# A change to a kernel

A Trainium2 kernel in raw Bass. Each change is traced through the code before it is run; then its result is given, and at the end why.

## The inputs

From the reference program:

~~~python
D_MODEL = 1024
BATCH = 1
SEQ = 256
DEPTH = 2
DEC_BATCH = 8
DEC_SEQ = 8
PAST_LEN = 2048
PAGE_SIZE = 128
N_META = 16
GDN_HEADS = 4
GDN_DK = 128
GDN_DV = 128
GDN_QK_W = GDN_HEADS * GDN_DK
GDN_V_W = GDN_HEADS * GDN_DV
GDN_CONV = 4
GDN_CONV_CH = 2 * GDN_QK_W + GDN_V_W
CHUNK = 64
SC_CH = D_MODEL - GDN_V_W
SC_CONV = 3
D_FF = 2816
NORM_EPS = 1e-6
L2_EPS = 1e-6
OFF_Q = 0
OFF_K = OFF_Q + GDN_QK_W
OFF_V = OFF_K + GDN_QK_W
OFF_Z = OFF_V + GDN_V_W
OFF_BETA = OFF_Z + GDN_V_W
OFF_A = OFF_BETA + GDN_HEADS
OFF_B = OFF_A + GDN_HEADS
OFF_C = OFF_B + SC_CH
OFF_H = OFF_C + SC_CH
PROJ_W = OFF_H + SC_CH
kernel_name = "hymba_gdn_shortconv_macaron_step"
_drawn_inputs = setup_inputs
def setup_inputs(seed: int = 0) -> dict:
    key = jax.random.key(seed)
    ks = jax.random.split(key, 20)
    nrm = jax.random.normal
    dt = jnp.exp(jax.random.uniform(ks[9], (DEPTH, GDN_HEADS), minval=math.log(1e-3), maxval=math.log(1e-1)))
    return {
        "x_prompt": nrm(ks[0], (BATCH, SEQ, D_MODEL), jnp.float32),
        "x_sample": nrm(ks[1], (DEC_BATCH, DEC_SEQ, D_MODEL), jnp.float32),
        "state_gdn": 0.1 * nrm(ks[2], (DEPTH, DEC_BATCH, GDN_HEADS, GDN_DK, GDN_DV), jnp.float32),
        "cache_gdn_conv": nrm(ks[3], (DEPTH, DEC_BATCH, GDN_CONV - 1, GDN_CONV_CH), jnp.float32),
        "cache_sconv": nrm(ks[4], (DEPTH, DEC_BATCH, SC_CONV - 1, SC_CH), jnp.float32),
        "meta_tokens": nrm(ks[5], (N_META, D_MODEL), jnp.float32),
        "w_in": nrm(ks[6], (DEPTH, D_MODEL, PROJ_W), jnp.float32) * D_MODEL ** -0.5,
        "w_out": nrm(ks[7], (DEPTH, D_MODEL, D_MODEL), jnp.float32) * D_MODEL ** -0.5,
        "conv_gdn": nrm(ks[8], (DEPTH, GDN_CONV, GDN_CONV_CH), jnp.float32) * GDN_CONV ** -0.5,
        "conv_sc": nrm(ks[10], (DEPTH, SC_CONV, SC_CH), jnp.float32) * SC_CONV ** -0.5,
        "a_log": jnp.log(jax.random.uniform(ks[11], (DEPTH, GDN_HEADS), minval=1.0, maxval=16.0)),
        "dt_bias": dt + jnp.log(-jnp.expm1(-dt)),
        "gdn_norm": 1.0 + 0.01 * nrm(ks[12], (DEPTH, GDN_DV), jnp.float32),
        "norm_gains": 1.0 + 0.01 * nrm(ks[13], (DEPTH, 6, D_MODEL), jnp.float32),
        "ffn1_gate": nrm(ks[14], (DEPTH, D_MODEL, D_FF), jnp.float32) * D_MODEL ** -0.5,
        "ffn1_up": nrm(ks[15], (DEPTH, D_MODEL, D_FF), jnp.float32) * D_MODEL ** -0.5,
        "ffn1_down": nrm(ks[16], (DEPTH, D_FF, D_MODEL), jnp.float32) * D_FF ** -0.5,
        "ffn2_gate": nrm(ks[17], (DEPTH, D_MODEL, D_FF), jnp.float32) * D_MODEL ** -0.5,
        "ffn2_up": nrm(ks[18], (DEPTH, D_MODEL, D_FF), jnp.float32) * D_MODEL ** -0.5,
        "ffn2_down": nrm(ks[19], (DEPTH, D_FF, D_MODEL), jnp.float32) * D_FF ** -0.5,
    }
def setup_inputs(seed=0):
    import zlib
    import numpy as np
    out = dict(_drawn_inputs(seed))
    spreads = {}
    factors = {}
    for name, (base, spread) in spreads.items():
        noise = np.random.default_rng([zlib.crc32(name.encode()), seed]).standard_normal(out[name].shape)
        drawn = base * np.exp(spread * noise) if base else spread * noise
        out[name] = jnp.asarray(drawn.astype(out[name].dtype))
    for name, factor in factors.items():
        out[name] = (out[name] * factor).astype(out[name].dtype)
    return out
~~~

## The kernel

This version passes the check below. Parts that the changes do not touch are left out, as marked.

~~~python
import itertools
from contextlib import ExitStack
import numpy as np
import concourse.bass as bass
from concourse import mybir
F32 = mybir.dt.float32
F32R = mybir.dt.float32r
ALU = mybir.AluOpType
ACT = mybir.ActivationFunctionType
P = 128
DEPTH = 2
D_MODEL = 1024
KT = D_MODEL // P
HEADS = 4
N_PROMPT, N_META = 256, 16
SEQS, SEQ_T = 8, 8
N_SAMPLE = SEQS * SEQ_T
T = N_PROMPT + N_SAMPLE + N_META
TT = 3
TP = TT * P
C_TILE = 2
META_AT = N_SAMPLE
D_FF = 2816
FT = D_FF // P
# ... lines 25 to 27 left out
EPS = 1e-6
# ... lines 29 to 47 left out
PR_IN = N_UP + N_DOWN
PR_OUT = PR_IN + 2 * N_IN
PRODUCTS = 2 * (N_UP + N_DOWN) + 2 * N_IN + 2 * N_OUT
# ... lines 51 to 57 stand in the diff
PART_KT = [(0, 3), (3, 6), (6, KT)]
# ... lines 59 to 65 stand in the diff
READ_AT, OUT_AT = 35, 49
TILES = [("qkv", n) for n in range(6)] + [("z", 0), ("qkv", 6), ("qkv", 7), ("z", 1), ("qkv", 8), ("z", 2), ("qkv", 9), ("z", 3),
                                         ("qkv", 10), ("qkv", 11)] + [("b", n) for n in range(4)]
# ... lines 69 to 81 left out
def delta_stages():
    after = {("kst",): [(("vt", C_TILE), LAG)]}
    for n, t in enumerate(ORDER):
        levels = LEVELS[t]
        after["vt", t] = []
        after["unit", t] = []
# ... lines 88 to 106 stand in the diff
        after["nv", t] = [(inverse, LAG), (read, LAG), (("vt", t), LAG)]
        after["o", t] = [(("nv", t), LAG), (("kt", t), LAG)]
        after["st", t] = [(("o", t), 0), (("kt", t), LAG)]
# ... lines 110 to 114 left out
    for half in range(2):
# ... lines 116 to 121 left out
    pairs = [(h, half) for half in range(2) for h in range(HEADS)]
    for k, (h, half) in enumerate(pairs):
# ... lines 124 to 133 left out
def mixer_steps():
# ... lines 135 to 137 left out
    slot_work = [[] for _ in range(end)]
# ... lines 139 to 146 left out
    slot_work[gates_at + 1] += [("gb", ORDER[1])]
    slot_work[gates_at + 2] += [("gb", ORDER[2]), ("table",)]
# ... lines 149 to 167 stand in the diff
        slot_work[scores_at + 2 * n + 1].append(("kk", t))
    for i in range(QKV_T + 4, tiles - 1):
# ... lines 170 to 172 left out
        at = (TILE_OF["z", n] + 1 - first) * PARTS
# ... lines 174 to 183 left out
    for n in range(READS):
        slot_work[READ_AT + n].append(("read", n))
    slot_work[OUT_AT].append(("oC",))
# ... lines 187 to 193 stand in the diff
            followers[other].append((name, lag))
    earliest = {("vt", t): silu_end + 3 for t in ORDER}
# ... lines 196 to 202 left out
    at = {}
# ... lines 204 to 238 left out
    for step in mixer_steps():
        if step[0] in EVACUATED_BY and step != ("o", C_TILE):
# ... lines 241 to 246 left out
    def __init__(self, sem, per_layer=0, by=1):
        self.sem, self.per, self.by = sem, per_layer, by
    def at(self, n, layer=0):
        return (layer * self.per + n + 1) * self.by
class Chain:
    def __init__(self, engine, sem):
        self.engine, self.sem, self.n = engine, sem, 0
    def step(self, ins):
        ins.then_inc(self.sem, 1)
        self.n += 1
        self.engine.wait_ge(self.sem, self.n)
def decoder_trunk(nc, io):
    ctx = ExitStack()
    with ctx:
        cursor = [(nc.sbuf_base + 63) // 64 * 64]
        def place(name, shape, dt, at):
            return nc.alloc_sbuf_tensor_at(name, shape, dt, offset=at)
        def region(nbytes):
            at = cursor[0]
            cursor[0] = (at + nbytes + 31) // 32 * 32
            return at
        def size(shape):
            return int(np.prod(shape[1:])) * 4
        def sb(name, shape, dt=F32):
            return place(name, shape, dt, region(size(shape)))
        def stack(at, *specs):
            out = []
            for name, shape, dt in specs:
                out.append(place(name, shape, dt, at))
                at += (size(shape) + 31) // 32 * 32
            return out, at
# ... lines 278 to 290 left out
        EPSC = sb("EPSC", [P, 2])
        HIST_G = sb("HIST_G", [P, DEPTH, QKV_T, SEQS, G_HIST])
# ... lines 293 to 308 stand in the diff
        ACCX = sb("ACCX", [P, TP])
        TMP = [sb(f"TMP{i}", [P, T]) for i in range(2)]
# ... lines 311 to 318 left out
        SSQ = sb("SSQ", [P, TT, 2 * HEADS])
        h_at = region(2 * FT * T * 4)
        (HH, HL), h_end = stack(h_at, ("HH", [P, FT, T], F32R), ("HL", [P, FT, T], F32R))
        (KTL, MI, _), e_end = stack(h_at, ("KTL", [P, TT, HEADS, P], F32), ("MI", [P, C_TILE, HEADS, P], F32),
                                    ("VSPARE", [P, HEADS, P], F32))
        (EXT,), at = stack(e_end - size([P, 2 * HEADS, G_LEN]), ("EXT", [P, QKV_T, G_LEN], F32))
        (OH, _, OL), _ = stack(at, ("OH", [P, HEADS, TP], F32R), ("OV", [P, HEADS, TP], F32),
                                  ("OL", [P, HEADS, TP], F32R))
        (QKV, UEXT, ZS, BY, QKM), at = stack(
            at, ("QKV", [P, QKV_T, TP], F32), ("UEXT", [P, 4, S_LEN], F32), ("ZS", [P, HEADS, T], F32),
# ... lines 329 to 341 stand in the diff
        SQ8 = place("SQ8", [P, KT, T], F32, at - size([P, KT, T]))
        g_at = region(8 * T * 4)
# ... lines 344 to 346 left out
        (VS, CV0, CV1, RB2), at = stack(g_at, ("VS", [P, TT, HEADS, P], F32), ("CV0", [P, G_LEN], F32),
                                   ("CV1", [P, G_LEN], F32), ("RB2", [P, T], F32))
# ... lines 349 to 354 left out
        (DA, EGB, KST), at = stack(y_at, ("DA", [P, TT, HEADS, P], F32), ("EGB", [P, HEADS, P], F32),
                                   ("KST", [P, HEADS, P], F32))
# ... lines 357 to 362 left out
        XB = {0: XM0[:, :, :], 1: XM1[:, :, :], 2: EGB[:, :, :]}
        NVP = DA
        PS = ctx.enter_context(nc.psum_tensor("PS", [P, 8, 512], F32))
        GROUP_ORDER, LEFT_PSUM, N_EVAC = delta_groups()
        GROUP_INDEX = {name: n for n, name in enumerate(GROUP_ORDER)}
        def sig(name, per, by=1):
            return Signal(ctx.enter_context(nc.semaphore(name)), per, by)
        def sem(name):
            return ctx.enter_context(nc.semaphore(name))
# ... lines 372 to 386 left out
        gate_scaled, up_scaled, silu_done, h_full, h_hi, h_lo = (
            sig(n, 2 * FT) for n in ("gate_scaled", "up_scaled", "silu_done", "h_full", "h_hi", "h_lo"))
        hist_set = sig("hist_set", 1)
# ... lines 390 to 396 stand in the diff
        seq_read, seq_keys, seq_out = sig("seq_read", 1), sig("seq_keys", 1), sig("seq_out", 1)
        new_hist, qk_hist = sig("new_hist", 2), sig("qk_hist", 1)
        key_norm, seq_copied = sig("key_norm", 1), sig("seq_copied", 1)
        small = sig("small", 1 + TT)
        to_act, to_dve = sig("to_act", 3 + TT), sig("to_dve", 1 + TT)
# ... lines 402 to 408 stand in the diff
        kst_zero = sig("kst_zero", 1)
        seq_spread = sig("seq_spread", 2 * HEADS)
# ... lines 411 to 416 left out
        def mask(name, width=P):
            return MK[:, MASKS.index(name), 0:width]
# ... lines 419 to 428 left out
        def heads_bank(name):
            return PS[:, 5 + GROUP_INDEX[name] % 3, :].rearrange("p (h n) -> p h n", h=HEADS)
# ... lines 431 to 443 stand in the diff
        P16 = PS[:, 4, 0:48].rearrange("p (t c) -> p t c", t=TT)
        CUM = PS[:, 5 + GROUP_INDEX["cum",] % 3, :]
# ... lines 446 to 452 stand in the diff
        (BETA, G, GC, EG, NEG_EG, KTS, EL, NK, CK, WQ, RO, T0, T1, T2, T3, T4) = (TOK[:, i, :, :] for i in range(16))
        def qT(cols):
# ... lines 455 to 459 left out
        def tcols(t):
            return slice(t * P, (t + 1) * P)
# ... lines 462 to 472 left out
        STEPS = mixer_steps()
# ... lines 474 to 476 left out
        NTH = {step: sum(other[0] == step[0] for other in STEPS[:n]) for n, step in enumerate(STEPS)}
        SEQ_NAMES = [name for name in GROUP_ORDER if name[0] == "sn"]
        SEQ_BUF = [SB0, SB1]
        def quad(n):
# ... lines 481 to 487 stand in the diff
            return (layer * CHUNKS + c) % SLOTS
        def loads_before(layer, c, half):
# ... lines 490 to 507 left out
        def silu_of(kind, n, layer):
            return act_out.at(SILUS.index((kind, n)), layer)
# ... lines 510 to 514 left out
        def _(sp):
# ... lines 516 to 523 left out
            def load_half(layer, c, half):
                slot, cols = slot_of(layer, c), piece(c, half)
# ... lines 526 to 578 left out
        def _(pool):
# ... lines 580 to 585 left out
            for layer in range(DEPTH):
# ... lines 587 to 599 left out
                for step in STEPS:
                    what, t = step[0], step[-1]
                    if what == "evac" and TILES[t][0] == "qkv":
# ... lines 603 to 605 left out
                        ins = pool.tensor_copy(NEW_G[:, n, 1:, :], seqs(EXT[:, n, G_SEQ0:])[:, :, SEQ_T:])
                        if n == 2 * HEADS - 1:
# ... lines 608 to 617 stand in the diff
                            pool.wait_ge(new_hist.sem, new_hist.at(0, layer))
                            pool.dma_start(io["new_g"][layer], NEW_G[:, :, :, :]).then_inc(hist_out.sem, 16)
# ... lines 620 to 635 left out
        def _(act):
            ch = Chain(act, chain_act)
            def split_high(layer, c, half):
                if layer == DEPTH:
                    return
                slot, cols = slot_of(layer, c), piece(c, half)
                act.wait_ge(*landed(layer, c, half))
                act.activation(WH[slot][:, cols], RAW[slot][:, cols], ACT.Copy).then_inc(split_hi.sem, 1)
# ... lines 644 to 724 left out
                        act.wait_ge(act_out.sem, silu_of("qkv", n - 4, layer))
# ... lines 726 to 731 left out
                    act.wait_ge(act_out.sem, silu_of("qkv", QKV_T - 4 + n, layer))
# ... lines 733 to 746 left out
            def evacuated(ins):
                ins.then_inc(evac["act"].sem, 1)
            def group(name, layer):
                act.wait_ge(filled.sem, filled.at(GROUP_INDEX[name], layer))
                return heads_bank(name)
# ... lines 752 to 756 left out
            def mixer(layer):
                act.preload_act_table(ACT.Exp)
                for step in STEPS:
# ... lines 760 to 766 left out
                    elif what == "sq":
                        act.wait_ge(act_out.sem, silu_of("qkv", t, layer))
                        if t >= 2:
                            act.wait_ge(sq_summed.sem, sq_summed.at(t - 2, layer))
                        act.activation(SQX[t % 2][:, :], QKV[:, t, :], ACT.Square).then_inc(qk_sq.sem, 1)
# ... lines 772 to 782 left out
                    elif what == "cum":
                        act.wait_ge(filled.sem, filled.at(GROUP_INDEX[step], layer))
# ... lines 785 to 789 left out
                    elif what == "key_norms":
                        act.wait_ge(to_act.sem, to_act.at(2, layer))
                        act.activation(NK, SSQ[:, :, HEADS:], ACT.Sqrt).then_inc(key_norm.sem, 1)
                    elif what == "gb":
                        act.wait_ge(dd_raw.sem, dd_raw.at(NTH[step], layer))
                        act.activation(DA[:, t, :, :], DA[:, t, :, :], ACT.Exp).then_inc(dd_exp.sem, 1)
                        evacuated(act.activation(QKM[:, t, :, :], heads_bank(step), ACT.Exp))
                    elif what == "vt":
                        act.wait_ge(key_norm.sem, key_norm.at(0, layer))
# ... lines 799 to 818 stand in the diff
                        if t == 0:
                            act.wait_ge(filled.sem, filled.at(GROUP_INDEX["y", C_TILE, LEVELS[C_TILE][-1]], layer))
                        else:
                            act.wait_ge(filled.sem, filled.at(GROUP_INDEX["kst",], layer))
# ... lines 823 to 826 left out
                    elif what == "key_twin":
                        act.wait_ge(key_lo.sem, key_lo.at(NTH["key_lo", t], layer))
                        one, two = KEY_LO[t]
                        act.activation(KSP[t][quad(two), :, :], KSP[t][quad(one), :, :].bitcast(F32),
                                       ACT.Copy).then_inc(key_twin.sem, 1)
# ... lines 832 to 836 left out
                    elif what == "val_twin":
                        act.wait_ge(val_lo.sem, val_lo.at(NTH["val_lo", t], layer))
                        one, two = VAL_LO[t]
                        act.activation(VSP[t][quad(two), :, :], VSP[t][quad(one), :, :].bitcast(F32),
                                       ACT.Copy).then_inc(val_twin.sem, 1)
                    elif what == "read" and t == READS - 1:
                        act.wait_ge(seq_read.sem, seq_read.at(0, layer))
                        act.wait_ge(kst_zero.sem, kst_zero.at(0, layer))
                        act.activation(KST[:, :, 0:N_SAMPLE], READ_QK[:, :, 1, :], ACT.Copy).then_inc(seq_keys.sem, 1)
                    elif what == "o" and t == C_TILE:
                        act.wait_ge(seq_out.sem, seq_out.at(0, layer))
                        act.activation(kT(tcols(t)), SEQ_READ, ACT.Copy)
                        act.activation(vT(tcols(t)), SEQ_READ, ACT.Square).then_inc(seq_copied.sem, 1)
# ... lines 850 to 855 left out
                    elif what == "rob":
                        act.wait_ge(o_full.sem, o_full.at(NTH[step], layer))
                        cols = slice(t * P, min((t + 1) * P, mixed(layer)))
# ... lines 859 to 908 left out
        def _(dve):
            ch = Chain(dve, chain_dve)
            def split_low(layer, c, half):
                if layer == DEPTH:
                    return
                slot, cols = slot_of(layer, c), piece(c, half)
# ... lines 915 to 947 left out
            def boundary(layer, j):
# ... lines 949 to 960 left out
                def add(m):
# ... lines 962 to 1068 left out
            def group(name, layer):
                dve.wait_ge(filled.sem, filled.at(GROUP_INDEX[name], layer))
                return heads_bank(name)
            def evacuated(ins):
                ins.then_inc(evac["dve"].sem, 1)
            def own(name, layer):
                dve.wait_ge(evac["dve"].sem, evac["dve"].at(LEFT_PSUM[name][1], layer))
            def act_group(name, layer):
                dve.wait_ge(evac["act"].sem, evac["act"].at(LEFT_PSUM[name][1], layer))
            def mixer(layer):
                for step in STEPS:
# ... lines 1080 to 1086 left out
                    elif what == "gate_read":
                        dve.wait_ge(filled.sem, filled.at(GROUP_INDEX["gate_rows",], layer))
                        evacuated(dve.tensor_tensor(ACCX[0:4 * HEADS, 0:T], GATE_ROWS, RB[0:4 * HEADS, :], ALU.mult))
                    elif what == "gate_cols":
                        dve.wait_ge(small.sem, small.at(0, layer))
# ... lines 1092 to 1098 left out
                    elif what == "gate_g":
# ... lines 1100 to 1108 left out
                        dve.tensor_tensor(SEQ_G, G[:, C_TILE, :].unsqueeze(2).to_broadcast(shape),
                                          IND[:, :].unsqueeze(1).to_broadcast(shape), ALU.mult).then_inc(gate_g.sem, 1)
                    elif what == "cum":
                        dve.wait_ge(filled.sem, filled.at(GROUP_INDEX[step], layer))
                        ch.step(dve.tensor_copy(GC, GCOL))
                        dve.tensor_tensor(T2, GLAST, GC, ALU.subtract).then_inc(to_act.sem, 1)
                    elif what == "norms":
# ... lines 1116 to 1125 stand in the diff
                        ch.step(dve.tensor_scalar(WQ, SSQ[:, :, 0:HEADS], EPS * P, None, ALU.mult))
                    elif what == "gb":
                        gb = group(step, layer)
# ... lines 1129 to 1132 left out
                    elif what == "qk":
                        group(step, layer)
                        act_group(("gb", t), layer)
                        dve.tensor_tensor(qT(tcols(t)), qT(tcols(t)), QKM[:, t, :, :], ALU.mult).then_inc(q_decayed.sem, 1)
                        dve.wait_ge(q_decayed.sem, q_decayed.at(NTH[step], layer))
                        dve.wait_ge(dd_exp.sem, dd_exp.at(NTH[step], layer))
                        evacuated(dve.tensor_tensor(QKM[:, t, :, :], group(step, layer), DA[:, t, :, :], ALU.mult))
                    elif what == "kk":
# ... lines 1141 to 1144 left out
                                                           ALU.mult, ALU.mult)
                        evacuated(ins)
                    elif what == "unit":
# ... lines 1148 to 1158 stand in the diff
                        dve.transpose(flat(NB[t][:, :, :]), flat(MB[t][:, :, :])).then_inc(turned.sem, 1)
# ... lines 1160 to 1193 stand in the diff
                        act_group(("vt", t), layer)
                        ks = group(step, layer)
# ... lines 1196 to 1212 left out
                    elif what == "key_lo":
                        dve.wait_ge(key_hi.sem, key_hi.at(NTH["key_hi", t], layer))
                        dve.tensor_tensor(KSP[t][quad(KEY_LO[t][0]), :, :], KTL[quad(t), C_TILE, :, :],
                                          KSP[t][quad(t), :, :].bitcast(F32), ALU.subtract).then_inc(key_lo.sem, 1)
                    elif what == "val_lo":
                        dve.wait_ge(val_hi.sem, val_hi.at(NTH["val_hi", t], layer))
                        dve.tensor_tensor(VSP[t][quad(VAL_LO[t][0]), :, :], NVP[quad(t), C_TILE, :, :],
                                          VSP[t][quad(t), :, :].bitcast(F32), ALU.subtract).then_inc(val_lo.sem, 1)
                    elif what == "spread":
                        _, h, half = step
# ... lines 1223 to 1231 left out
                    elif what == "sn":
                        _, h, half = step
# ... lines 1234 to 1246 left out
                    elif what == "rob":
                        cols = slice(t * P, min((t + 1) * P, mixed(layer)))
# ... lines 1249 to 1260 left out
                    elif what == "o_low":
                        cols = slice(t * P, min((t + 1) * P, mixed(layer)))
# ... lines 1263 to 1315 left out
        def _(pe):
# ... lines 1317 to 1323 left out
            def split(layer, c, half):
                pe.wait_ge(split_lo.sem, split_lo.at(PIECE[c] + half, layer))
# ... lines 1326 to 1443 left out
            def evacuated(name, layer):
                engine, count = LEFT_PSUM[name]
                pe.wait_ge(evac[engine].sem, evac[engine].at(count, layer))
# ... lines 1447 to 1452 left out
            def per_head_products(name, layer, lhsT, rhs, transpose=False):
# ... lines 1454 to 1460 left out
                ins.then_inc(filled.sem, 1)
# ... lines 1462 to 1466 left out
            def mixer(layer):
                def mirror_made(t, m):
                    pe.wait_ge(mirrored.sem, mirrored.at(NTH["mirror", t, m], layer))
                if layer == 0:
                    pe.wait_ge(in_masks, 64)
                for step in STEPS:
# ... lines 1473 to 1475 left out
                    elif what == "part":
                        _, i, part = step
# ... lines 1478 to 1488 left out
                    elif what == "sq_sum":
                        pe.wait_ge(qk_sq.sem, qk_sq.at(t, layer))
# ... lines 1491 to 1497 stand in the diff
                        for kt in range(KT):
                            xh, xl = x_tile(kt, T)
# ... lines 1500 to 1509 left out
                        ins.then_inc(filled.sem, 1)
                    elif what == "gate_cols":
# ... lines 1512 to 1514 left out
                        ins.then_inc(small.sem, 1)
                    elif what == "cum":
# ... lines 1517 to 1523 left out
                        ins.then_inc(filled.sem, 1)
# ... lines 1525 to 1527 left out
                    elif what == "qk":
                        pe.wait_ge(act_out.sem, silu_of("qkv", 2 * HEADS - 1, layer))
# ... lines 1530 to 1532 left out
                    elif what == "vt":
                        pe.wait_ge(act_out.sem, silu_of("qkv", QKV_T - 1, layer))
                        per_head_products(step, layer, lambda h: vT(tcols(t))[:, h, :], None, transpose=True)
                    elif what == "x":
                        _, t, m = step
                        if m == 2:
# ... lines 1539 to 1557 stand in the diff
                    elif what == "y":
                        _, t, m = step
                        evacuated(("x", t, m), layer)
                        if m > 2:
                            mirror_made(t, m // 2)
# ... lines 1563 to 1588 stand in the diff
                        if t == 0:
                            pe.wait_ge(states_in.sem, states_in.at(0, layer))
                            pe.wait_ge(proj_read.sem, proj_read.at(3, layer))
                            pe.wait_ge(q_decayed.sem, q_decayed.at(ORDER.index(C_TILE), layer))
                        for s in range(half * SEQS // 2, (half + 1) * SEQS // 2):
                            own = slice(s * SEQ_T, (s + 1) * SEQ_T)
                            cols = slice(N_PROMPT + s * SEQ_T, N_PROMPT + (s + 1) * SEQ_T)
# ... lines 1596 to 1617 left out
                    elif what == "nv":
                        evacuated(("kst",) if t == C_TILE else ("ks", t), layer)
                        if t == C_TILE:
# ... lines 1621 to 1632 stand in the diff
                        evacuated(("kt", t), layer)
                        part = slice(META_AT, META_AT + N_META) if t == C_TILE else slice(0, P)
                        per_head_products(step, layer, lambda h: KTL[part, t, h, :], lambda h: NVP[part, t, h, :])
                    elif what == "o" and t != C_TILE:
                        evacuated(("nv", t), layer)
                        pe.wait_ge(q_decayed.sem, q_decayed.at(ORDER.index(t), layer))
# ... lines 1639 to 1644 left out
                        ins.then_inc(filled.sem, 1)
                    elif what == "sn":
                        _, h, half = step
                        pe.wait_ge(key_twin.sem, key_twin.at(NTH["key_twin", half], layer))
                        pe.wait_ge(seq_spread.sem, seq_spread.at(NTH[step], layer))
                        bank_free(step, layer)
                        pe.matmul(heads_bank(step), KSP[half][:, h, :], SEQ_BUF[NTH[step] % 2][:, :, :],
                                  start=True, stop=True).then_inc(filled.sem, 1)
                    elif what == "o_cols":
# ... lines 1654 to 1657 left out
                        pe.wait_ge(to_act.sem, to_act.at(2 + NTH[step], layer))
# ... lines 1659 to 1661 left out
                        ins.then_inc(small.sem, 1)
# ... lines 1663 to 1700 left out
def constants():
    at = np.arange(P)
# ... lines 1703 to 1705 left out
    found = {
        "ident": row == col, "ones": row >= 0, "incl_full": row <= col, "incl_seq": (row <= col) & same,
# ... lines 1708 to 1714 stand in the diff
        found[f"bar_{name}"] = np.where(found[f"incl_{name}"], 0.0, BARRED)
# ... lines 1716 to 1728 stand in the diff
    a = a.reshape(*a.shape[:-1], a.shape[-1] // P, P)
    return np.moveaxis(a, -1, 0)
def layout(a):
# ... lines 1732 to 1737 left out
    def pairs(w):
# ... lines 1739 to 1786 left out
~~~

## The check

Each version is built for the chip and then run in the instruction-level simulator with its race detector on. The run must end, and the outputs must be finite and agree with the reference within bounds. A version can fail by a data race, a semaphore race, a deadlock, NaN or inf, wrong values, a read of memory that it has not written, or a refusal by the build. The simulator fills memory that was never written with NaN and refuses most reads of bytes that still belong to an earlier tile. The race detector takes semaphore waits and drains, with what follows from them, as order. Queue order serves between TensorE's matmuls and transposes, except in the row-tile case below; on another engine it does not order a compute instruction's write after an earlier compute instruction's read, whatever the distance. It also counts as data races, when nothing orders them, two engines on one PSUM bank and 32-partition quadrant, reads included; two matmuls from different row tiles of one tiling mode into one bank and quadrant; and two Pool instructions in which different Q7 cores both read or both write the same 16 partitions, the cores being counted from each operand's start partition. A wait on an engine's compute instruction covers its earlier compute instructions. Most reads of SBUF or PSUM bytes last written under another tensor's name are refused, padding included.

## Change 1, to the kernel above

~~~diff
--- before.py
+++ after.py
@@ -51,7 +51,7 @@
 C_GAIN, C_CG, C_CS, C_GN = 0, 48, 96, 108
 N_PAR = 109
 MASKS = ["ident", "ones", "incl_full", "incl_seq", "same_seq", "bar_full", "bar_seq"]
-SMALL_MASKS = ["pair", "ident", "lv2", "lv4", "lv8", "lv8_meta", "lv16"]
+SMALL_MASKS = ["pair", "ident", "lv2", "lv4", "lv8", "lv8_meta", "lv16", "lv32"]
 LEVELS = {0: [2, 4, 8, 16, 32, 64], 1: [2, 4, 8, 16, 32, 64], 2: [2, 4, 8]}
 ORDER = [2, 0, 1]
 PARTS = 3
@@ -59,7 +59,7 @@
 LAG = 2
 PER_SLOT = 2
 NO_PRODUCTS = ("unit", "nt", "o_inv", "o_low", "spread", "key_hi", "key_lo", "key_twin", "val_hi", "val_lo", "val_twin", "mirror", "place")
-SQUARE = 32
+SQUARE, HALF = 32, 64
 BEHIND = ("rob", "o_inv", "o_low")
 QUAD = 32
 READS = 2 * HEADS
@@ -88,19 +88,16 @@
         after["nt", t] = [(("unit", t), 1)]
         for m in levels:
             after["x", t, m] = [(("nt", t), 1) if m == 2 else (("y", t, m // 2), LAG)]
-            if m == SQUARE:
+            if m == HALF:
                 after["place", t] = [(("mirror", t, m // 2), 1)]
-            if m == 2 * SQUARE:
-                after["x", t, m].append((("place", t), 1))
-                after["yt", t, m] = [(("x", t, m), LAG)]
+                after["yt", t, m] = [(("x", t, m), LAG), (("mirror", t, m // 2), 1)]
                 continue
             after["y", t, m] = [(("x", t, m), LAG)]
             if m > 2:
                 after["y", t, m].append((("mirror", t, m // 2), 1))
-            if m < SQUARE:
-                after["mirror", t, m] = [(("y", t, m), 1)]
+            after["mirror", t, m] = [(("y", t, m), 1)]
         inverse = ("mirror", t, levels[-1]) if t == C_TILE else ("yt", t, levels[-1])
-        after["kt", t] = [(inverse, 1)] if t == C_TILE else [(("x", t, levels[-1]), 1)]
+        after["kt", t] = [(inverse, 1)]
         if n > 0:
             after["ks", t] = [(("st", ORDER[n - 1]), LAG), (("vt", t), LAG)]
         read = ("ks", t) if n > 0 else ("kst",)
@@ -149,19 +146,20 @@
     tile = [TILE_OF["qkv", n] for n in range(QKV_T)]
     conv_at = {n: max(5 + 2 * (n - 4), (tile[n] - first) * PARTS + 4) for n in range(4, QKV_T)}
     sq_at, rows_at = {0: 2, 1: 3}, {}
-    for i in range(HEADS):
+    for i in range(2 * HEADS):
         if i >= 2:
             sq_at[i] = max(conv_at[i] + 2 if i in conv_at else 0, rows_at[i - 2])
         rows_at[i] = max(sq_at[i] + 2, rows_at[i - 1] + 1 if i else 6)
         slot_work[rows_at[i]].append(("sq_sum", i))
-        if i + 2 < HEADS and rows_at[i] >= (conv_at[i + 2] + 2 if i + 2 in conv_at else 0):
+        if i + 2 < 2 * HEADS and rows_at[i] >= (conv_at[i + 2] + 2 if i + 2 in conv_at else 0):
             slot_work[rows_at[i]].append(("sq", i + 2))
             sq_at[i + 2] = rows_at[i]
     for i, at in conv_at.items():
         slot_work[at] += [("tap", tile[i]), ("conv", tile[i])]
         slot_work[at + 1].append(("silu", tile[i]))
-    scores_at = conv_at[2 * HEADS - 1] + 4
-    slot_work[scores_at - 1] += [("kt", t) for t in ORDER]
+        if i < 2 * HEADS and sq_at[i] > rows_at[i - 2]:
+            slot_work[sq_at[i]].append(("sq", i))
+    scores_at = rows_at[2 * HEADS - 1] + 1
     slot_work[scores_at].append(("norms",))
     for n, t in enumerate(ORDER):
         slot_work[scores_at + 2 * n].append(("qk", t))
@@ -187,7 +185,6 @@
     slot_work[end - 3].append(("hi", N_IN - 1, 0))
     slot_work[end - 2] += [("lo", N_IN - 1, 0), ("hi", N_IN - 1, 1)]
     after = delta_stages()
-    after = {name: [need for need in before if need[0][0] != "kt"] for name, before in after.items() if name[0] != "kt"}
     followers = {name: [] for name in after}
     for name, before in after.items():
         for other, lag in before:
@@ -293,16 +290,13 @@
         HIST_S = sb("HIST_S", [P, DEPTH, 4, SEQS, S_HIST])
         GATE_P = sb("GATE_P", [P, DEPTH, 2, HEADS])
         MK = sb("MK", [P, len(MASKS), P])
-        SMK = sb("SMK", [P, len(SMALL_MASKS), SQUARE])
+        SMK = sb("SMK", [P, len(SMALL_MASKS), HALF])
         IND = sb("IND", [P, SEQS + 1])
         IND4 = sb("IND4", [P, SEQS // 2])
         RB = sb("RB", [P, T])
         sq_at = region(3 * TP * 4)
         (SQX0, SQX1, ACCY), sq_end = stack(sq_at, ("SQX0", [P, TP], F32), ("SQX1", [P, TP], F32), ("ACCY", [P, TP], F32))
-        half = [P, HEADS, 2 * SQUARE]
-        (XM0, N64_0, XM1, N64_1), xm_end = stack(
-            sq_at, ("XM0", half, F32), ("N64_0", half, F32), ("XM1", half, F32), ("N64_1", half, F32))
-        inverse_at = [region(2 * size([P, HEADS, SQUARE])) for t in range(C_TILE)]
+        (XM0, XM1), xm_end = stack(sq_at, ("XM0", [P, HEADS, P], F32), ("XM1", [P, HEADS, P], F32))
         SQX = [SQX0, SQX1]
         assert xm_end <= sq_end - (TP - T) * 4
         SQY = [sb(f"SQY{i}", [P, TP]) for i in range(2)]
@@ -329,13 +323,12 @@
             ("BY", [P, 4, T], F32), ("QKM", [P, TT, HEADS, P], F32))
         assert at <= h_end, (at - h_at, h_end - h_at)
         per_tile = size([P, HEADS, P])
-        NB, MB, N64 = [], [], []
+        NB, MB = [], []
         for t in range(TT):
-            pair = [(f"NB{t}", [P, HEADS, SQUARE], F32), (f"MB{t}", [P, HEADS, SQUARE], F32)]
-            (nb, mb), _ = stack(h_at + (TT + C_TILE) * per_tile if t == C_TILE else inverse_at[t], *pair)
+            home = h_at + (TT + C_TILE if t == C_TILE else t) * per_tile
+            (nb, mb), _ = stack(home, (f"NB{t}", [P, HEADS, HALF], F32), (f"MB{t}", [P, HEADS, HALF], F32))
             NB.append(nb)
             MB.append(mb)
-        N64 = [N64_0, N64_1]
         SB0 = place("SB0", [P, HEADS, P], F32R, at - (TT - C_TILE) * per_tile)
         SB1 = place("SB1", [P, HEADS, P], F32R, sq_at)
         VSP0 = place("VSP0", [P, HEADS, P], F32R, h_at + (TT + C_TILE) * per_tile)
@@ -390,7 +383,7 @@
         proj_read = sig("proj_read", 2 * N_IN)
         tap0, conv_done = sig("tap0", QKV_T + 4), sig("conv_done", QKV_T)
         act_out = sig("act_out", QKV_T + 4)
-        qk_sq, sq_summed = sig("qk_sq", HEADS), sig("sq_summed", HEADS)
+        qk_sq, sq_summed = sig("qk_sq", 2 * HEADS), sig("sq_summed", 2 * HEADS)
         mix_y, mix_hi, mix_lo = sig("mix_y", 4), sig("mix_hi", 2), sig("mix_lo", 2)
         o_hi, o_lo = sig("o_hi", TT), sig("o_lo", TT)
         q_decayed = sig("q_decayed", TT)
@@ -402,7 +395,7 @@
         gate_g = sig("gate_g", 1)
         dd_raw, dd_exp = sig("dd_raw", TT), sig("dd_exp", TT)
         pair_set, turned = sig("pair_set", TT), sig("turned", TT)
-        mirrored = sig("mirrored", sum(m < SQUARE for levels in LEVELS.values() for m in levels))
+        mirrored = sig("mirrored", sum(m < HALF for levels in LEVELS.values() for m in levels))
         inverse_blank, placed = sig("inverse_blank", 1), sig("placed", C_TILE)
         filled = sig("filled", len(GROUP_ORDER))
         evac = {"dve": sig("evac_dve", N_EVAC["dve"]), "act": sig("evac_act", N_EVAC["act"])}
@@ -431,13 +424,13 @@
         def small_mask(name):
             return SMK[:, SMALL_MASKS.index(name), :]
         def block(b):
-            return slice(b * SQUARE, (b + 1) * SQUARE)
+            return slice(b * HALF, (b + 1) * HALF)
         def small_bank(name, n):
             return heads_bank(name)[:, :, 0:n]
         def even(ap, m):
             return ap.rearrange("p h (b two m) -> p h b two m", two=2, m=m)[:, :, :, 0, :]
         def half_bank(name, m):
-            return small_bank(name, SQUARE // 2).rearrange("p h (b m) -> p h b m", m=m)
+            return small_bank(name, HALF // 2).rearrange("p h (b m) -> p h b m", m=m)
         def flat(ap):
             return ap.rearrange("p h n -> p (h n)")
         GATE_ROWS = PS[0:4 * HEADS, 5 + GROUP_INDEX["gate_rows",] % 3, 0:T]
@@ -446,7 +439,7 @@
         GCOL = CUM[:, 24:36].rearrange("p (t h) -> p t h", t=TT)
         GLAST = CUM[:, 36:48].rearrange("p (t h) -> p t h", t=TT)
         SEQ_GL = CUM[:, 48:84].rearrange("p (h s) -> p h s", h=HEADS)
-        Q_COLS = PS[:, 4, 48:60].rearrange("p (t c) -> p t c", t=TT)
+        QK_COLS = PS[:, 4, 48:72].rearrange("p (t c) -> p t c", t=TT)
         O_COLS = PS[:, 4, 72:84].rearrange("p (t h) -> p t h", t=TT)
         Y_COLS, X_COLS = PS[:, 7, 400:400 + TT], PS[:, 6, 400:400 + TT]
         Y_ROWS, X_ROWS = PS[:, 7, 0:TP], PS[:, 6, 0:TP]
@@ -481,7 +474,6 @@
             return slice(n * QUAD, (n + 1) * QUAD)
         KEY_HI, KEY_LO = [(0, 1), (0, 1)], [(2, 3), (2, 3)]
         VAL_HI, VAL_LO = [(0, 2), (1, 3)], [(1, 3), (0, 2)]
-        KEYS_LAST = [step[1] for step in STEPS if step[0] == "kt"][-1]
         SILUS = [TILES[step[1]] for step in STEPS if step[0] == "silu"]
         program = ctx.enter_context(nc.Block())
         def slot_of(layer, c):
@@ -608,10 +600,7 @@
                             ins.then_inc(qk_hist.sem, 1)
                             pool.wait_ge(qk_hist.sem, qk_hist.at(0, layer))
                             pool.wait_ge(conv_done.sem, conv_done.at(n, layer))
-                            pool.memset(MI[:, :, :, :], 0.0)
-                            pool.wait_ge(sq_summed.sem, sq_summed.at(HEADS - 1, layer))
-                            for home in N64:
-                                ins = pool.memset(home[0:2 * SQUARE, :, :], 0.0)
+                            ins = pool.memset(MI[:, :, :, :], 0.0)
                             ins.then_inc(inverse_blank.sem, 1)
                         if n == QKV_T - 1:
                             ins.then_inc(new_hist.sem, 1)
@@ -799,20 +788,13 @@
                         scaled_copy(VS[:, t, :, :], step, layer, NK[:, t, :])
                     elif what == "kt":
                         act.wait_ge(evac["act"].sem, evac["act"].at(LEFT_PSUM["cum",][1], layer))
-                        keys = group(step, layer)
-                        if NTH[step] == 0:
-                            act.wait_ge(qk_hist.sem, qk_hist.at(0, layer))
-                        for h in range(HEADS):
-                            ins = act.activation(KTL[:, t, h, :], keys[:, h, :], ACT.Square,
-                                                 accum_out=SSQ[:, t, HEADS + h:HEADS + h + 1])
-                        ch.step(ins)
+                        if t != C_TILE:
+                            act.wait_ge(filled.sem, filled.at(GROUP_INDEX["yt", t, LEVELS[t][-1]], layer))
                         scaled_copy(KTL[:, t, :, :], step, layer, KTS[:, t, :])
                     elif what == "place":
                         act.wait_ge(inverse_blank.sem, inverse_blank.at(0, layer))
-                        act.wait_ge(mirrored.sem, mirrored.at(NTH["mirror", t, SQUARE // 2], layer))
+                        act.wait_ge(mirrored.sem, mirrored.at(NTH["mirror", t, SQUARE], layer))
                         for b in range(2):
-                            act.activation(N64[t][block(b), :, block(b)], NB[t][block(b), :, :], ACT.Copy)
-                        for b in (3, 2, 1, 0):
                             ins = act.activation(MI[block(b), t, :, block(b)], MB[t][block(b), :, :], ACT.Copy)
                         ins.then_inc(placed.sem, 1)
                     elif what == "key_hi":
@@ -1116,10 +1098,8 @@
                         ch.step(dve.tensor_tensor(RB2[:, :], RB[:, :], RB[:, :], ALU.mult))
                         act_group(("cum",), layer)
                         ch.step(dve.tensor_scalar(NEG_EG, EG, -1.0, None, ALU.mult))
-                        dve.wait_ge(sq_summed.sem, sq_summed.at(HEADS - 1, layer))
-                        act_group(("kt", KEYS_LAST), layer)
-                        dve.tensor_scalar(SSQ[:, :, 0:HEADS], Q_COLS, EPS, None, ALU.add)
-                        ch.step(dve.tensor_scalar(SSQ[:, :, HEADS:], SSQ[:, :, HEADS:], EPS, None, ALU.add))
+                        dve.wait_ge(sq_summed.sem, sq_summed.at(2 * HEADS - 1, layer))
+                        ch.step(dve.tensor_scalar(SSQ[:, :, :], QK_COLS, EPS, None, ALU.add))
                         dve.reciprocal(T0, SSQ[:, :, HEADS:]).then_inc(to_act.sem, 1)
                         dve.wait_ge(to_act.sem, to_act.at(2, layer))
                         dve.tensor_tensor(CK, T0, BETA, ALU.mult)
@@ -1148,11 +1128,11 @@
                         if NTH[step] == 0:
                             dve.wait_ge(qk_hist.sem, qk_hist.at(0, layer))
                         own(("kk", t), layer)
-                        for b in range(P // SQUARE):
-                            pairs = small_mask("pair")[block(b), :].unsqueeze(1).to_broadcast([SQUARE, HEADS, SQUARE])
+                        for b in range(2):
+                            pairs = small_mask("pair")[block(b), :].unsqueeze(1).to_broadcast([HALF, HEADS, HALF])
                             ins = dve.tensor_tensor(MB[t][block(b), :, :], DA[block(b), t, :, block(b)], pairs, ALU.mult)
                         ch.step(ins)
-                        ident = small_mask("ident").unsqueeze(1).to_broadcast([P, HEADS, SQUARE])
+                        ident = small_mask("ident").unsqueeze(1).to_broadcast([P, HEADS, HALF])
                         dve.tensor_tensor(MB[t][:, :, :], ident, MB[t][:, :, :], ALU.subtract).then_inc(pair_set.sem, 1)
                     elif what == "nt":
                         dve.wait_ge(pair_set.sem, pair_set.at(NTH["unit", t], layer))
@@ -1160,34 +1140,30 @@
                     elif what == "mirror":
                         _, t, m = step
                         own(("y", t, m), layer)
-                        dve.transpose(flat(MB[t][:, :, :]), flat(NB[t][:, :, :])).then_inc(mirrored.sem, 1)
+                        if m < SQUARE:
+                            ins = dve.transpose(flat(MB[t][:, :, :]), flat(NB[t][:, :, :]))
+                        else:
+                            for low in range(0, P, HALF):
+                                top, bottom = slice(low, low + SQUARE), slice(low + SQUARE, low + HALF)
+                                ins = dve.transpose(MB[t][top, :, SQUARE:HALF], NB[t][bottom, :, 0:SQUARE])
+                        ins.then_inc(mirrored.sem, 1)
                     elif what == "x":
                         _, t, m = step
                         group(step, layer)
-                        if m == 2 * SQUARE:
+                        if m == HALF:
                             evacuated(dve.tensor_copy(XB[t][m:P, :, 0:m], heads_bank(step)[m:P, :, 0:m]))
-                        elif m == SQUARE:
-                            for b in (1, 3):
-                                ins = dve.tensor_copy(XB[t][block(b), :, 0:m], small_bank(step, m)[block(b), :, :])
-                            evacuated(ins)
                         else:
                             name = "lv8_meta" if t == C_TILE and m == 8 else f"lv{m}"
-                            low = small_mask(name)[:, 0:SQUARE // 2].unsqueeze(1).to_broadcast([P, HEADS, SQUARE // 2])
-                            evacuated(dve.tensor_tensor(XB[t][:, :, 0:SQUARE // 2], small_bank(step, SQUARE // 2), low, ALU.mult))
+                            low = small_mask(name)[:, 0:HALF // 2].unsqueeze(1).to_broadcast([P, HEADS, HALF // 2])
+                            evacuated(dve.tensor_tensor(XB[t][:, :, 0:HALF // 2], small_bank(step, HALF // 2), low, ALU.mult))
                     elif what == "y":
                         _, t, m = step
                         group(step, layer)
-                        if m == SQUARE:
-                            dve.wait_ge(inverse_blank.sem, inverse_blank.at(0, layer))
-                            out = small_bank(step, m)
-                            dve.tensor_scalar(N64[t][block(1), :, block(0)], out[block(1), :, :], -1.0, None, ALU.mult)
-                            dve.tensor_scalar(MI[block(2), t, :, block(3)], out[block(2), :, :], -1.0, None, ALU.mult)
-                            evacuated(dve.tensor_scalar(MI[block(0), t, :, block(1)], out[block(0), :, :], -1.0, None, ALU.mult))
-                        else:
-                            evacuated(dve.tensor_tensor(even(NB[t][:, :, :], m), even(NB[t][:, :, :], m), half_bank(step, m),
-                                                        ALU.subtract))
+                        evacuated(dve.tensor_tensor(even(NB[t][:, :, :], m), even(NB[t][:, :, :], m), half_bank(step, m),
+                                                    ALU.subtract))
                     elif what == "yt":
                         _, t, m = step
+                        dve.wait_ge(inverse_blank.sem, inverse_blank.at(0, layer))
                         evacuated(dve.tensor_scalar(MI[0:m, t, :, m:P], group(step, layer)[0:m, :, 0:m], -1.0, None, ALU.mult))
                     elif what in ("kst", "ks"):
                         t = C_TILE if what == "kst" else t
@@ -1491,7 +1467,7 @@
                         if t == 0:
                             pe.wait_ge(to_act.sem, to_act.at(0, layer))
                         for q in range(TT):
-                            ins = pe.matmul(Q_COLS[:, q, t:t + 1], SQX[t % 2][:, tcols(q)], mask("ones", 1), start=True, stop=True)
+                            ins = pe.matmul(QK_COLS[:, q, t:t + 1], SQX[t % 2][:, tcols(q)], mask("ones", 1), start=True, stop=True)
                         ins.then_inc(sq_summed.sem, 1)
                     elif what == "gate_rows":
                         pe.wait_ge(w8_lo.sem, w8_lo.at(0, layer))
@@ -1539,19 +1515,13 @@
                             pe.wait_ge(turned.sem, turned.at(NTH["nt", t], layer))
                         else:
                             evacuated(("y", t, m // 2), layer)
-                        if m == 2 * SQUARE:
-                            pe.wait_ge(placed.sem, placed.at(NTH["place", t], layer))
                         bank_free(step, layer)
                         out = heads_bank(step)
                         for h in range(HEADS):
-                            if m == 2 * SQUARE:
-                                ins = pe.matmul(out[m:P, h, 0:m], DA[0:m, t, h, m:P], N64[t][0:m, h, :], start=True, stop=True)
-                            elif m == SQUARE:
-                                for b in (0, 2):
-                                    ins = pe.matmul(out[block(b + 1), h, 0:m], DA[block(b), t, h, block(b + 1)],
-                                                    NB[t][block(b), h, :], start=True, stop=True)
+                            if m == HALF:
+                                ins = pe.matmul(out[m:P, h, 0:m], DA[0:m, t, h, m:P], NB[t][0:m, h, :], start=True, stop=True)
                             else:
-                                for b in range(P // SQUARE):
+                                for b in range(2):
                                     ins = pe.matmul(half_bank(step, m)[block(b), h, :, :], DA[block(b), t, h, block(b)],
                                                     even(NB[t][block(b), :, :], m)[:, h, :, :], start=True, stop=True)
                         ins.then_inc(filled.sem, 1)
@@ -1563,26 +1533,20 @@
                         bank_free(step, layer)
                         out = heads_bank(step)
                         for h in range(HEADS):
-                            if m == SQUARE:
-                                pe.matmul(out[block(1), h, 0:m], MB[t][block(1), h, :], XB[t][block(1), h, 0:m], start=True, stop=True)
-                                for b in (0, 2):
-                                    ins = pe.matmul(out[block(b), h, 0:m], XB[t][block(b + 1), h, 0:m], MB[t][block(b + 1), h, :],
-                                                    start=True, stop=True)
-                            else:
-                                for b in range(P // SQUARE):
-                                    ins = pe.matmul(out[block(b), h, 0:SQUARE // 2], MB[t][block(b), h, :],
-                                                    XB[t][block(b), h, 0:SQUARE // 2], start=True, stop=True)
+                            for b in range(2):
+                                ins = pe.matmul(out[block(b), h, 0:HALF // 2], MB[t][block(b), h, :],
+                                                XB[t][block(b), h, 0:HALF // 2], start=True, stop=True)
                         ins.then_inc(filled.sem, 1)
                     elif what == "yt":
                         _, t, m = step
                         evacuated(("x", t, m), layer)
+                        mirror_made(t, m // 2)
                         bank_free(step, layer)
                         for h in range(HEADS):
-                            ins = pe.matmul(heads_bank(step)[0:m, h, 0:m], XB[t][m:P, h, 0:m], MI[m:P, t, h, m:P],
+                            ins = pe.matmul(heads_bank(step)[0:m, h, 0:m], XB[t][m:P, h, 0:m], MB[t][m:P, h, :],
                                             start=True, stop=True)
                         ins.then_inc(filled.sem, 1)
                     elif what == "kt":
-                        pe.wait_ge(act_out.sem, silu_of("qkv", 2 * HEADS - 1, layer))
                         per_head_products(step, layer, lambda h: kT(tcols(t))[:, h, :], None, transpose=True)
                     elif what == "read":
                         h, half = t // 2, t % 2
@@ -1621,12 +1585,13 @@
                             mirror_made(t, LEVELS[t][-1])
                             bank_free(step, layer)
                             for h in range(HEADS):
-                                for b in range(P // SQUARE):
+                                for b in range(2):
                                     ins = pe.matmul(heads_bank(step)[block(b), h, :], MB[t][block(b), h, :], VS[block(b), t, h, :],
                                                     start=True, stop=True)
                             ins.then_inc(filled.sem, 1)
                         else:
                             evacuated(("yt", t, LEVELS[t][-1]), layer)
+                            pe.wait_ge(placed.sem, placed.at(NTH["place", t], layer))
                             per_head_products(step, layer, lambda h: MI[:, t, h, :], lambda h: VS[:, t, h, :])
                     elif what == "st":
                         evacuated(("nv", t), layer)
@@ -1708,7 +1673,7 @@
         "same_seq": same,
         "pair": (row + 1 == col) & (row % 2 == 0),
     }
-    for m in (2, 4, 8, 16):
+    for m in (2, 4, 8, 16, 32):
         found[f"lv{m}"] = (row // (2 * m) == col // (2 * m)) & (row // m % 2 == 1) & (col // m % 2 == 0)
     found["lv8_meta"] = found["lv8"] & (row >= META_AT)
     for name in ("full", "seq"):
@@ -1716,13 +1681,13 @@
     masks = np.stack([np.broadcast_to(found[name], (P, P)) for name in MASKS], axis=1).astype(np.float32)
     ind = (chunk[:, None] == np.arange(SEQS + 1)[None, :]).astype(np.float32)
     ind4 = (at[:, None] % QUAD // SEQ_T == np.arange(SEQS // 2)[None, :]).astype(np.float32)
-    small = np.zeros((P, len(SMALL_MASKS), SQUARE), np.float32)
-    inside = at % SQUARE
+    small = np.zeros((P, len(SMALL_MASKS), HALF), np.float32)
+    inside = at % HALF
     for n, name in enumerate(SMALL_MASKS):
-        width = SQUARE if name in ("pair", "ident") else SQUARE // 2
-        m = 0 if width == SQUARE else int(name[2:].split("_")[0])
+        width = HALF if name in ("pair", "ident") else HALF // 2
+        m = 0 if width == HALF else int(name[2:].split("_")[0])
         j = np.arange(width)
-        cols = j if width == SQUARE else j // m * 2 * m + j % m
+        cols = j if width == HALF else j // m * 2 * m + j % m
         small[:, n, 0:width] = found[name][row, at[:, None] - inside[:, None] + cols[None, :]]
     return masks, small, ind, ind4
 def features_first(a):
~~~

### Trace

1. Hunks in order.
 - Masks gain `lv32`. `HALF = 64` joins `SQUARE = 32`.
 - `delta_stages`: a mirror exists for every m below 64, `place` follows mirror 32, `x` 64 no longer needs `place`, and `kt` follows the inverse.
 - Slots: `sq_sum`/`sq` run for 8 tiles, `scores_at` moves, and the filter that dropped `kt` from `after` goes.
 - SBUF: SMK is 64 wide, XM0/XM1 become [P,4,128], N64 goes, and NB/MB become [P,4,64], those of tiles 0 and 1 at `h_at + t*per_tile`.
 - Semaphores: `qk_sq`, `sq_summed` and `mirrored` get new counts.
 - PSUM: QK_COLS is bank 4, columns 48:72.
 - Pool blanks only MI. ACT `kt` and `place` change.
 - DVE `norms`, `unit`, `mirror`, `x`, `y`, `yt` change.
 - PE `sq_sum`, `x`, `y`, `yt`, `kt`, `nv` change. `constants` follows.

2. Semaphore counts. `mirrored` is 5 + 5 + 3 = 13. The stages make mirrors 2..32 for tiles 0 and 1, and 2, 4, 8 for tile 2, also 13. `placed` stays 2. `sq_summed` is 8, with eight `("sq_sum", i)`. These agree across the layer offset.

3. Is every `sq` emitted exactly once? The loop emits i+2 if `rows_at[i]` has reached conv+2. The second loop emits i if `sq_at[i] > rows_at[i - 2]`. These conditions are complementary for 4..7, because otherwise `sq_at[i]` equals `rows_at[i-2]`. Taking `first` as 4 (its line is left out): rows 6, 7, 8, 9, 10, 11; conv 6 at 13 gives sq 15, rows 17; conv 7 at 16 gives sq 18, rows 20; scores 21. Silu 7 at 17 precedes sq 7. The squaring of i waits `sq_summed.at(t-2)`, whose sum stands no later in the slots, so no cycle appears.

4. Bank 4. Columns 48:72 hold 24 values and O_COLS starts at 72. Could a later sum collide with the DVE read of P16? PE `sq_sum` 0 waits `to_act.at(0)` and the other seven follow on PE. DVE's `gate_cols` lines are left out, but only sums behind that wait are added. `norms` reads after `sq_summed.at(7)`, and `o_cols` waits the `to_act` of `norms` or a later one. No new unordered pair is seen.

5. XM space. XM0 and XM1 take 4096 bytes; the limit is 4608 - 192 = 4416, so the assert holds. XM0 lies over SQX0 and part of SQX1. The DVE wait on `sq_summed.at(7)` precedes every `x`. XM1 reaches bytes 3072..4096, inside ACCY, where N64_1 used to live from the memset onward. SB1 also lies at `sq_at`, over XM0; XM0 is now read by `yt` rather than only up to `y` 32. The SB1 writer `spread` is DVE, and a DVE that has passed `group(("yt", 0, 64))` has the read covered. The position of `spread` is left out, so a small doubt remains.

6. NB/MB homes. Each pair is 2 x 1024 = 2048 bytes, exactly one tile. Tile 2 sits in VSPARE, tiles 0 and 1 on KTL[:, 0] and KTL[:, 1]. The EXT bytes beneath: DVE waits `qk_hist` before the first `unit` write, and `norms` has the squares of all eight q/k tiles, hence their silus and convolutions.

7. Arithmetic of level 32. The mask has columns j = 0..31, row odd 32-block, column even. `x`: DA.T @ NB[:, 0:32], both 64-row blocks; the mask keeps the bottom 32 rows. `y`: MB.T is the inverse so far, diagonal in 32-blocks, so the top result is 0 and the bottom is N22 A21 N11, subtracted into NB[bottom, 0:32]. Right. `half_bank(step, 32)` has b = 1; shapes agree.

8. Does the 32-block transpose suffice? The Trainium skill on VectorE says the DVE transposes 32x32 blocks only. For m < 32 the 64-wide matrices are zero outside the 32-diagonals, so transposing each block in place is right. For m = 32, `dve.transpose(MB[t][top, :, SQUARE:HALF], NB[t][bottom, :, 0:SQUARE])` moves the one off-diagonal block, heads streaming as four 32-wide blocks, for low = 0 and 64. The operand is 3-D with stride 64 where the others are flattened; the Trainium skill does not say the instruction refuses that. The values are right.

9. Level 64. `x`: DA[0:64, .., 64:P].T @ NB[0:64] = A21 N11, after `evacuated(("y", t, 32))`. `yt`: XB.T @ MB[64:P] is the transpose of N22 A21 N11, after `mirror_made(t, 32)`, negated into MI[0:64, .., 64:P]. MI's lower left stays blank from the memset, and `yt` now waits `inverse_blank`. `place` fills both 64 diagonals, and `nv` waits `placed`. MI is complete for `nv`.

10. PE tiles. `x` and `y` send rows 0..63 to partitions 0..63 and rows 64..127 to 64..127; `x` 64 and `yt` use one row tile each. No quadrant gets two row tiles inside a group, and `bank_free` separates groups. DVE two-input operands start in equal quadrants: DA and SMK both at block(b).

11. `kt` without its old waits. `kT` silus: PE `qk` waits silu 7 and comes earlier. KTL[:, 2] over EXT: PE reaches `kt` 2 after `evacuated(("x", 2, 8))`, behind DVE's `qk_hist` wait. SSQ is now wholly written by `norms`, so no accumulator is missing.

12. KTL[:, t] over NB/MB for t = 0, 1. Readers: PE `x`, `y`, `yt` are covered by ACT's added wait on `filled` of `yt`. The DVE mirror is covered through PE's `mirror_made`. ACT `place` reads MB and ACT `kt` writes it later; queue order does not cover that pair. What orders them? PE waits `placed` only at `nv`, whose lag is 2 against `kt`'s 1. A transitive chain would need some ACT increment after `place` to be waited for before `kt`'s wait is met.

13. Are there such chains? `place` may stand about two slots after `y` 32, `kt` about five. Between them stand up to two groups per slot with rotating banks, and ACT/DVE handovers such as `hi`/`lo`, `key_hi`/`key_lo` and `vt` evacuations that DVE and PE wait on. Any one closes the pair. Their slots come from left-out lines, so this remains possible but unproven as a fault.

14. Weighing. Counts, algebra, masks, spaces and PE tiles close. The riskiest access is ACT's `kt` write over MB. The line `act.wait_ge(filled.sem, filled.at(GROUP_INDEX["yt", t, LEVELS[t][-1]], layer))` closes it for PE and DVE, and for `place` only through intermediate handovers. The forecast is a pass, with a data race at that pair as the main alternative.

Verdict before the run: it passes the check (chance of passing: 64 in 100).

### Result

The version failed with a data race.

~~~text
RaceCondition: Single-core race (core 0)
WRITE(KTL_97) without proper synchronization with prior op READ(MB0_110) which is Activation instruction #280, but this WRITE is only synchronized with Activation instructions through #279.
Prior Instruction I-1391 : ACT Activation wait:S[mirrored]>=12 out=[dt.float32@MI_98_set:[[1024, 64], [128, 4], [1, 64]]] in=[dt.float32@MB0_110_set:[[256, 64], [1, 256]], 0, 1, 0] func=ActivationFunctionType.Copy 
Current Instruction I-1408 : ACT Activation out=[dt.float32@KTL_97_set+256:[[1536, 128], [1, 128]]] in=[dt.float32@PS_set+3840:[[4096, 128], [1, 128]], 0, dt.float32@TOK_89_set+62:[[192, 128], [1, 1]], 0] func=ActivationFunctionType.Copy 
~~~

## Trying a fix

Step 12 found this pair: `place` reads MB0_110 as Activation #280, and head 2 of `kt` writes KTL_97 at +256, ordered only through #279. The repair needs a wait on `placed` before `kt`'s copy for tiles 0 and 1; the `yt` wait does not supply it.

~~~diff
--- before.py
+++ after.py
@@ -791,4 +791,5 @@
                         if t != C_TILE:
                             act.wait_ge(filled.sem, filled.at(GROUP_INDEX["yt", t, LEVELS[t][-1]], layer))
+                            act.wait_ge(placed.sem, placed.at(NTH["place", t], layer))
                         scaled_copy(KTL[:, t, :, :], step, layer, KTS[:, t, :])
                     elif what == "place":
~~~

`placed` is incremented by the second copy of `place`, so the wait covers both reads of MB for tiles 0 and 1. It adds no increment, and PE's `nv` already waits for the same count. A deadlock would need `kt` before `place` in ACT's order; the message shows I-1391 before I-1408 for tile 0, and tile 1 likely follows suit. The main risk is a hidden second fault, over SB1 or in the values of the 32-block transpose. Chance of passing: 82 in 100.

The patched version passed the check.

The pass confirms the missing edge and that the `placed` wait brings no deadlock; the patched version was not run on a chip. The patch cures the fault. It gives up only the start of heads 0 and 1, which cover `NB`, before `place` has finished. A `placed` wait on PE in `yt` would also serve. The order of `place` and `kt` for tile 1 was a guess at left-out lines.

## Why change 1 failed

The deciding rule is the check's: queue order on ACT does not order a write after an earlier read. Before the change, `NB` and `MB` of tiles 0 and 1 had their own `inverse_at` regions, so `kt` did not touch them.

The Trainium skill on PSUM calls ScalarE's queue strict FIFO; whether this write could overtake the read on a chip is unsettled and was not run.

The trace in hindsight. Step 12 found the exact pair: "ACT `place` reads MB and ACT `kt` writes it later; queue order does not cover that pair." Step 13 went wrong. It listed hoped-for handovers, "Any one closes the pair", and step 14 then treated the pair as closed "through intermediate handovers" without quoting one.

A handover closes it only if an ACT increment at or after `place`'s reads is waited for on the path to `kt`'s write. The printed waits of `x` 64, `yt` and `kt` contain none. The diff also shows the loss: `pe.wait_ge(placed.sem, placed.at(NTH["place", t], layer))` was removed from `x` 64, where it would have made `filled` of `yt` imply `placed`. It was put back only in `nv`. Together with the new `home`, that pointed to a race. The patched version has the wait on ACT itself.

Step 5 also has a false clause, that `XM0` is now read by `yt` "rather than only up to `y` 32". The left operand `XB[t][m:P, h, 0:m]` of `yt` is unchanged in the diff, and `XB[0]` is `XM0`, so `yt` read it before the change too. This had no part in the failure.

The recounts stand: 13 mirrors, 4096 bytes against 4416, and `kt` at five slots after `y` 32 against two for `place`.

To carry over. When a change overlays a buffer on another tensor or moves a wait to a later consumer, check every reader of the old buffer against the new writer, including a reader on the writer's own queue, unless that queue is TensorE's and no two row tiles are involved. For a compute instruction's read, count the pair as open until the read's own increment, or that of a later compute instruction on its engine, is shown to be waited for before the write, directly or through a chain of waits, or a drain orders the two.
